# A change to a kernel

A Trainium2 kernel in Tile. Each change is traced through the code before it is run; then its result is given, and at the end why.

## The inputs

From the reference program:

~~~python
D_MODEL = 1024
BATCH = 1
SEQ = 1024
DEPTH = 1
HEAD_DIM = 64
MIX_WIDTH = D_MODEL
N_FOX_HEADS = MIX_WIDTH // (2 * HEAD_DIM)
N_SWA_HEADS = MIX_WIDTH // (2 * HEAD_DIM)
N_SWA_KV_HEADS = 2
SWA_GROUP = N_SWA_HEADS // N_SWA_KV_HEADS
WINDOW = 128
Q_BLOCK = 128
ROPE_THETA = 10000.0
N_MEM = 256
N_XATTN_HEADS = 4
XATTN_HEAD_DIM = D_MODEL // N_XATTN_HEADS
N_GROUPS = 4
EXPERTS_PER_GROUP = 8
N_EXPERTS = N_GROUPS * EXPERTS_PER_GROUP
TOP_K_IN_GROUP = 2
D_EXPERT = 512
ROW_BLOCK = 128
LN_EPS = 1e-5
FOX_W = N_FOX_HEADS * HEAD_DIM
SWA_Q_W = N_SWA_HEADS * HEAD_DIM
SWA_KV_W = N_SWA_KV_HEADS * HEAD_DIM
IN_SIZES = (FOX_W, FOX_W, FOX_W, N_FOX_HEADS, SWA_Q_W, SWA_KV_W, SWA_KV_W)
IN_PROJ_W = sum(IN_SIZES)
kernel_name = 'hybrid_fox_swa_sink_hmoe_deepnorm'
~~~

The reference program's inputs, by name, type and shape:

~~~text
x: float32 [1, 1024, 1024]
mem: float32 [1, 256, 1024]
positions: int32 [1, 1024]
w_in: float32 [1, 1024, 2312]
b_forget: float32 [1, 8]
sinks: float32 [1, 8]
w_mix_out: float32 [1, 1024, 1024]
ln_mix_g: float32 [1, 1024]
ln_mix_b: float32 [1, 1024]
w_xq: float32 [1, 1024, 1024]
w_xkv: float32 [1, 1024, 2048]
w_xout: float32 [1, 1024, 1024]
ln_x_g: float32 [1, 1024]
ln_x_b: float32 [1, 1024]
w_route_group: float32 [1, 1024, 4]
b_route_group: float32 [1, 4]
w_route_expert: float32 [1, 4, 1024, 8]
b_route_expert: float32 [1, 4, 8]
w_exp_gate: float32 [1, 32, 1024, 512]
w_exp_up: float32 [1, 32, 1024, 512]
w_exp_down: float32 [1, 32, 512, 1024]
ln_ffn_g: float32 [1, 1024]
ln_ffn_b: float32 [1, 1024]
~~~

## The kernel

This version passes the check below. Parts that the changes do not touch are left out, as marked.

~~~python
import math
from contextlib import ExitStack
import numpy as np
import concourse.bass as bass
import concourse.tile as tile
from concourse import mybir
from concourse._compat import with_exitstack
F32 = mybir.dt.float32
F32R = mybir.dt.float32r
BF16 = mybir.dt.bfloat16
I32 = mybir.dt.int32
U32 = mybir.dt.uint32
AF = mybir.ActivationFunctionType
OP = mybir.AluOpType
AX = mybir.AxisListType
P = 128
T = 1024
NT = T // P
D = 1024
ND = D // P
NEXP = 32
DE = 512
NEG = -1.0e30
ALPHA = 2.0 ** 0.25
EPS = 1e-5
GSC = 2.0 / ALPHA
SLOTS_A = 19
SLOTS = 27
CAPE = 1024
PRE = [6, 7, 8, 9, 10, 12, 16, 24]
WX = 32
RX = 17
NR = 7
COMB = [((1, 3), (3, 5), (5, 7), (7, 9)), ((1, 3), (3, 5), (5, 7), (7, 9)), ((1, 2), (2, 3), (3, 4), (4, 5)), ((0, 0), (1, 1))]
FAR = 1 << 20
LOWS = {"xl", "wol", "Al", "B0"}
LONG = {"xh", "xl", "woh", "wol", "Ah", "Al", "B0", "B1", "g2v", "b2v", "g1v", "b1v", "cs_", "cB", "rt", "fs", "zero", "wm"}
def f(ap):
    return ap.bitcast(F32)
def MANUAL(tc):
    return None
@with_exitstack
def layer(ctx, tc, xT, x, memT, pos, wqk, wv, wf, wsq, wskv, b_forget, sinks, w_out, g1, b1,
          wxkv, wxqT, wxo, g2, b2, gb2, wr, br, wgu, wd, g3, b3, invf, out, dbg=None):
    nc = tc.nc
    consts = ctx.enter_context(tc.tile_pool(name="consts", bufs=1))
    sm = ctx.enter_context(tc.tile_pool(name="small", bufs=2))
    dr = ctx.enter_context(tc.tile_pool(name="dr", bufs=1, space=bass.MemoryType.DRAM))
    pools = ExitStack()
    ps = pools.enter_context(tc.tile_pool(name="ps", bufs=1, space=bass.MemoryType.PSUM))
    psS = pools.enter_context(tc.tile_pool(name="psS", bufs=1, space=bass.MemoryType.PSUM))
    blk = ExitStack()
    s4p = ctx.enter_context(tc.tile_pool(name="s4", bufs=SLOTS))
    r0p = ctx.enter_context(tc.tile_pool(name="r0p", bufs=NR))
    s4a = pools.enter_context(tc.tile_pool(name="s4a", bufs=SLOTS_A - NR))
# ... lines 56 to 58 left out
    blk.enter_context(tc.block(schedule_with_timeline_sim=True))
    nlow = {}
    def s4(name, shape=(P, 1024), dt=F32):
        if name in LOWS:
            nlow[name] = nlow.get(name, 0) + 1
            if nlow[name] <= NR:
                return r0p.tile(list(shape), dt, tag="r0", name=name)
        if name in LONG:
            return s4a.tile(list(shape), dt, tag="s4a", name=name)
        return s4p.tile(list(shape), dt, tag="s4", name=name)
    def pw1(name, shape=(P, 512), dt=F32):
        return ps.tile(list(shape), dt, tag="w", name=name, bufs=4)
    def pS(name, shape=(P, 1024)):
        return psS.tile(list(shape), F32, tag="S", name=name, bufs=2)
    pav = pw1
    mm = nc.tensor.matmul
    def split(raw, hi, lo):
        nc.scalar.activation(hi, raw, AF.Copy)
        nc.vector.tensor_sub(lo, raw, f(hi))
    def mm3(o, ah, al, bh, bl, st, sp):
        mm(o, ah, bh, start=st, stop=False, skip_group_check=True)
        mm(o, ah, bl, start=False, stop=False, skip_group_check=True)
        mm(o, al, bh, start=False, stop=sp, skip_group_check=True)
    class Stream:
        def __init__(self, name, srcs, shape, ahead=2):
            self.name, self.srcs, self.shape, self.ahead = name, srcs, list(shape), ahead
            self.raw, self.hl = {}, {}
            self.nl = self.ns = 0
        def load(self, n):
            while self.nl < min(n, len(self.srcs)):
                r = s4(self.name + "r", self.shape)
                nc.sync.dma_start(r, self.srcs[self.nl])
                self.raw[self.nl] = r
                self.nl += 1
        def split(self, n):
            self.load(n)
            while self.ns < min(n, len(self.srcs)):
                hi, lo = s4(self.name + "h", self.shape, F32R), s4(self.name + "l", self.shape, F32R)
                split(self.raw.pop(self.ns), hi, lo)
                self.hl[self.ns] = (hi, lo)
                self.ns += 1
        def get(self, i, pre=1):
            self.split(i + 1)
            self.load(i + 1 + self.ahead)
            self.split(i + 1 + pre)
            return self.hl.pop(i)
    def weave(main, fill):
        for want in main:
            got = 0.0
            while got < want:
                c = next(fill, None)
                if c is None:
                    break
                got += c
    def drain(g):
        for _ in g:
            pass
    def bcast(name, src, pool=None, n=D, q=None):
        v_ = s4(name, (P, n)) if pool is None else pool.tile([P, n], F32, name=name)
        (q or nc.gpsimd).dma_start(v_, bass.AP(tensor=src.tensor, offset=src.offset, ap=[[0, P], [1, n]]))
        return v_
    oT_d = dr.tile([NT, P, ND, P], F32, name="oT_d")
    h1_d = dr.tile([T, D], F32, name="h1_d")
    h2_d = dr.tile([T, D], F32, name="h2_d")
    c_d = dr.tile([8, T], F32, name="c_d")
    y_d = dr.tile([2 * T, D], F32, name="y_d")
    xr, kvr = [], []
    wf_sb = consts.tile([P, ND, 32], F32, name="wf_sb")
    nc.vector.memset(wf_sb, 0.0)
    for k in range(ND):
        r, w = s4("xraw"), None
        xr.append(r)
        if k % 4 == 0:
            w = s4("wskvr", (P, 4, 256))
            kvr.append(w)
        if k == 0:
            for a in range(2):
                nc.sync.dma_start(r[:, 512 * a:512 * a + 512], xT[0][:, 512 * a:512 * a + 512])
                ks = slice(a, 1 + 3 * a)
                nc.sync.dma_start(w[:, ks], wskv[0][:, ks])
            continue
# ... lines 140 to 146 left out
    identF = consts.tile([P, P], F32, name="identF")
    nc.vector.tensor_scalar(identF, jp, 0.0, None, op0=OP.is_equal)
    identR = consts.tile([P, P], F32R, name="identR")
    nc.vector.tensor_copy(identR, identF)
    identB = consts.tile([P, P], BF16, name="identB")
    nc.vector.tensor_copy(identB, identF)
    low = consts.tile([P, P], BF16, name="low")
    nc.vector.tensor_scalar(low, jp, 0.0, None, op0=OP.is_gt)
    onesB = consts.tile([P, P], BF16, name="onesB")
    nc.vector.memset(onesB, 1.0)
    upto = consts.tile([P, P], F32, name="upto")
    nc.vector.tensor_scalar(upto, jp, 0.0, None, op0=OP.is_ge)
    onesF = consts.tile([P, P], F32, name="onesF")
    nc.vector.memset(onesF, 1.0)
    causal = consts.tile([P, P], BF16, name="causal")
    nc.vector.tensor_scalar(causal, jp, 0.0, -NEG, op0=OP.is_gt, op1=OP.mult)
    sel = consts.tile([P, 8], F32, name="sel")
# ... lines 164 to 166 left out
    SQ = Stream("wsq", [wsq[a] for a in range(4)], (P, 2, 512))
    WV = Stream("wv", [wv[h, a] for h in range(2) for a in range(2)],
                (P, 4, 256))
    QK = Stream("wqk", [wqk[i] for i in range(8)], (P, 8, P))
    WK = Stream("wk", [wxkv[c] for c in range(8)], (P, 8, P))
    WO = Stream("wo", [w_out[k] for k in range(ND)], (P, 1024))
    XQ = Stream("wxq", [wxqT[c] for c in range(8)], (P, 1024))
    WVm = Stream("wvm", [wxkv[8 + c] for c in range(8)], (P, 8, P))
    XO = Stream("wxo", [wxo[c] for c in range(8)], (P, 1024))
    ME = [Stream("mem", [memT[a] for a in range(2)], (P, 4, 256))
# ... lines 177 to 180 left out
    pi = consts.tile([P, NT], I32, name="pi")
    nc.gpsimd.dma_start(pi, pos)
    iv = consts.tile([P, 32], F32, name="iv")
    nc.gpsimd.dma_start(iv, bass.AP(tensor=invf.tensor, offset=invf.offset, ap=[[0, P], [1, 32]]))
    sinkB = consts.tile([P, 8], F32, name="sinkB")
    nc.gpsimd.dma_start(sinkB, bass.AP(tensor=sinks.tensor, offset=sinks.offset, ap=[[0, P], [1, 8]]))
    nsink = consts.tile([P, 8], F32, name="nsink")
    pf_ = consts.tile([P, NT], F32, name="pf_")
    def rotary():
# ... lines 190 to 205 left out
        sr = rt[:, 3]
        nc.vector.tensor_scalar(sr, rr, lim, -lim, op0=OP.min, op1=OP.max)
        nc.scalar.activation(sinT, sr, AF.Sin)
        nc.scalar.activation(sr, rr, AF.Sin, scale=0.5)
# ... lines 210 to 212 left out
    def masks():
        wm = s4("wm", (P, 2, 256))
        maskW, mask0 = wm[:, 0], wm[:, 1]
        nc.vector.tensor_scalar(maskW[:, 0:P], jp, 0.0, NEG, op0=OP.is_le, op1=OP.mult)
        nc.vector.tensor_scalar(maskW[:, P:], jp, 0.0, NEG, op0=OP.is_gt, op1=OP.mult)
        nc.vector.tensor_scalar(mask0[:, 0:P], jp, 0.0, NEG, op0=OP.is_gt, op1=OP.mult)
        nc.vector.memset(mask0[:, P:], NEG)
        return maskW, mask0
    KV = [pS("pkv", (P, 4, 256)) for _ in range(2)]
    pf = [pw1("pf") for _ in range(2)]
    xh, xl, wk_h, wk_l = [], [], [], []
    for k in range(ND):
        h_, l_ = s4("xh", dt=F32R), s4("xl", dt=F32R)
        xh.append(h_)
        xl.append(l_)
        if k % 4 == 0:
            w_h, w_l = s4("wskvh", (P, 4, 256), F32R), s4("wskvl", (P, 4, 256), F32R)
            wk_h.append(w_h)
            wk_l.append(w_l)
        if k == 0:
            for a in range(2):
                c, ks = slice(512 * a, 512 * a + 512), slice(a, 1 + 3 * a)
                split(xr[k][:, c], h_[:, c], l_[:, c])
                split(kvr[0][:, ks], w_h[:, ks], w_l[:, ks])
# ... lines 237 to 240 left out
        for t in range(NT):
            ts = slice(t * P, t * P + P)
            mm3(KV[t // 4][:, t % 4], h_[:, ts], l_[:, ts], wk_h[k // 4][:, k % 4], wk_l[k // 4][:, k % 4],
                k == 0 and t % 2 == 0, k == ND - 1)
# ... lines 245 to 258 left out
    KH = [s4("KH", dt=F32R) for _ in range(2)]
    KL = [s4("KL", dt=F32R) for _ in range(2)]
    Vs = s4("Vs", (P, NT, P))
    def rope_(o, z, n, t):
        t2 = s4("t2", (P, n, 2, 32))
        z4 = z.rearrange("p (h a d) -> p h a d", a=2, d=32)
        o4 = o.rearrange("p (h a d) -> p h a d", a=2, d=32)
        cb = cosT[:, t, None, :].to_broadcast([P, 2 * n, 32])
        sb = sinT[:, t, None, :].to_broadcast([P, n, 32])
        nc.vector.tensor_mul(o.rearrange("p (h d) -> p h d", d=32), z.rearrange("p (h d) -> p h d", d=32), cb)
        nc.vector.tensor_mul(t2[:, :, 0], z4[:, :, 1], sb)
        nc.vector.tensor_mul(t2[:, :, 1], z4[:, :, 0], sb)
        nc.gpsimd.tensor_sub(o4[:, :, 0], o4[:, :, 0], t2[:, :, 0])
        nc.gpsimd.tensor_add(o4[:, :, 1], o4[:, :, 1], t2[:, :, 1])
# ... lines 273 to 292 left out
    def k_flip(b, nk):
        ts = slice(4 * b * P, (4 * b + 4) * P)
        for a in range(4):
            pt = pw1("ptk", (P, 4, P), F32R)
            for t in range(4):
                nc.tensor.transpose(pt[:, t], nk[a // 2][:, t, a % 2].rearrange("p a d -> p (a d)"), identR)
            src = f(pt.rearrange("p t c -> p (t c)"))
            if a < 2:
                nc.vector.tensor_copy(KH[a][:, ts], src)
            else:
                nc.scalar.activation(KL[a - 2][:, ts], src, AF.Copy)
            yield
# ... lines 305 to 315 left out
        ns = s4("ns", (P, 8, 2, 64), F32R)
# ... lines 317 to 320 left out
    def q_flip(t):
        n2 = qst[t].rearrange("p h a d -> p h (a d)")
        qs_t = s4("qsw", (P, 8, P), F32R)
        for b in range(2):
            pt = pw1("ptq", (P, 4, P), F32R)
            for a in range(4):
                nc.tensor.transpose(pt[:, a], n2[:, 4 * b + a], identR)
            if b:
                nc.vector.tensor_copy(qs_t[:, 4:8], f(pt))
            else:
                nc.scalar.activation(qs_t[:, 0:4], f(pt), AF.Copy)
        qst[t] = qs_t
    V = {}
    def v_proj(half, t):
        if t % 4 == 0:
            V[half, t // 4] = s4("V", (P, 4, 256))
        pv = pw1("pv", (P, 256))
        ts = slice(t * P, t * P + P)
        for k in range(ND):
            h_, l_ = WV.hl[2 * half + k // 4]
            mm3(pv, xh[k][:, ts], xl[k][:, ts], h_[:, k % 4], l_[:, k % 4], k == 0, k == ND - 1)
            yield 328
        nc.scalar.activation(V[half, t // 4][:, t % 4], pv, AF.Copy)
    def swa_main():
        st = {}
        def score(t, g):
            if g == 0:
                q_flip(t)
            keys = slice(max(t - 1, 0) * P, max(t - 1, 0) * P + 256)
            S = pS("Ss", (P, 4, 256))
            for j in range(4):
                mm(S[:, j], qst[t][:, 4 * g + j], KH[g][:, keys], start=j % 2 == 0, stop=False,
                   skip_group_check=True)
                mm(S[:, j], qst[t][:, 4 * g + j], KL[g][:, keys], start=False, stop=True,
                   skip_group_check=True)
            st[t, g] = S
        def soft1(t, g):
            S = st[t, g]
            m_ = sm.tile([P, 4], F32, name="m_")
# ... lines 360 to 363 left out
            es = sm.tile([P, 4], F32, name="es")
            nc.vector.tensor_sub(es, m_, nsink[:, 4 * g:4 * g + 4])
            nc.scalar.activation(es, es, AF.Exp)
            l_ = sm.tile([P, 4], F32, name="l_")
# ... lines 368 to 372 left out
        def soft2(t, g):
            p_, l_, es = st[t, g]
            nc.vector.tensor_add(l_, l_, es)
            nc.vector.reciprocal(l_, l_)
            for j in range(4):
                nc.vector.tensor_scalar(p_[:, j], p_[:, j], l_[:, j:j + 1], None, op0=OP.mult)
        def flip(t, g):
            p_ = st[t, g][0]
            pw = s4("ptw", (P, 2, 512))
            for kb in range(2 if t else 1):
                pt = pw1("ptp", (P, 4, P))
                for j in range(4):
                    nc.tensor.transpose(pt[:, j], p_[:, j, kb * P:kb * P + P], identF)
                if kb:
                    nc.vector.tensor_copy(pw[:, kb], pt.rearrange("p a b -> p (a b)"))
                else:
                    nc.scalar.activation(pw[:, kb], pt.rearrange("p a b -> p (a b)"), AF.Copy)
            st[t, g] = pw
        def value(t):
            av = pw1("avs")
            nk = 2 if t else 1
            for kb in range(nk):
                for g in range(2):
                    mm(av[64 * g:64 * g + 64, :], Vs[:, max(t - 1, 0) + kb, 64 * g:64 * g + 64],
                       st[t, g][:, kb], start=kb == 0, stop=kb == nk - 1, skip_group_check=True)
            o_ = sm.tile([P, 4, P], F32, name="osw", tag="o2k")
            nc.scalar.activation(o_.rearrange("p a b -> p (a b)"), av, AF.Copy)
            nc.gpsimd.dma_start(oT_d[t][:, 4:8, :], o_)
# ... lines 401 to 416 left out
    def with_flips(g, f_):
        for n, c in enumerate(g):
            yield c
            if n % 2:
                next(f_, None)
# ... lines 422 to 462 left out
    def run_sums():
        lf, pre = fox_c
        pc_ = pw1("pcs", (P, 8 * NT))
        mm(pc_, upto, lf.rearrange("p h t -> p (h t)"), start=True, stop=False)
        mm(pc_, onesF, pre.rearrange("p h t -> p (h t)"), start=False, stop=True)
        cs1 = sm.tile([P, 8 * NT], F32, name="cs1")
        nc.vector.tensor_copy(cs1, pc_)
        pt = pw1("pcT", (8 * NT, P))
        nc.tensor.transpose(pt, cs1, identF)
        cs2 = sm.tile([8 * NT, P], F32, name="cs2")
        nc.vector.tensor_copy(cs2, pt)
        nc.gpsimd.dma_start(c_d.rearrange("h (t p) -> (h t) p", p=P), cs2)
    def fox_proj(p, res):
        QS = []
# ... lines 477 to 490 left out
        KS = [s4("KS", (P, T), F32R) for _ in range(2)]
# ... lines 492 to 504 left out
        CB = [bcast("cB", c_d[2 * p + h, :]) for h in range(2)]
        res.append((QS, KS, K2, CB))
    def fox_main(p, QS, KS, K2, CB, scale):
        st, PT = {}, {}
        def score(i, h):
# ... lines 510 to 512 left out
            S = pS("S")
# ... lines 514 to 523 left out
            m_ = sm.tile([P, 1], F32, name="fm")
# ... lines 525 to 527 left out
            l_ = sm.tile([P, 1], F32, name="fl")
            nc.scalar.activation(p_[:, 0:n], S[:, 0:n], AF.Exp, bias=m_, scale=-1.0, accum_out=l_)
            st[i, h] = (p_, l_)
        def soft2(i, h):
            n = (i + 1) * P
            p_, l_ = st[i, h]
            nc.vector.reciprocal(l_, l_)
            nc.vector.tensor_scalar(p_[:, 0:n], p_[:, 0:n], l_, None, op0=OP.mult)
# ... lines 536 to 551 left out
        def value(i2):
# ... lines 553 to 563 left out
            o_ = sm.tile([P, 2, P], F32, name="ofx", tag="o2k")
# ... lines 565 to 595 left out
    def fill2():
        yield from fill1()
        yield from fox_proj(0, res)
# ... lines 599 to 611 left out
    nhalf = consts.tile([P, 1], F32, name="nhalf")
    nc.vector.memset(nhalf, -0.5)
    def norm1(y, res_, o):
        nc.vector.scalar_tensor_tensor(o, res_, ALPHA, y, op0=OP.mult, op1=OP.add)
        st6 = sm.tile([P, 2, 6], F32, name="st6")
        for a in range(2):
            nc.vector.bn_stats(st6[:, a], o[:, a * 512:a * 512 + 512])
        mv = sm.tile([P, 2], F32, name="mv")
        nc.vector.bn_aggr(mv, st6)
        rs = sm.tile([P, 1], F32, name="rs")
        nc.gpsimd.tensor_scalar(rs, mv[:, 1:2], EPS, None, op0=OP.add)
        nc.gpsimd.tensor_tensor(rs, rs, nhalf, op=OP.pow)
        return mv, rs
    def norm2(t_, mv, rs, g, b, o):
        nc.vector.scalar_tensor_tensor(t_, t_, mv[:, 0:1], g, op0=OP.subtract, op1=OP.mult)
        nc.vector.scalar_tensor_tensor(o, t_, rs, b, op0=OP.mult, op1=OP.add)
# ... lines 628 to 630 left out
    def ld_o(t):
        if t < NT:
            raw_o[t] = s4("ot", (P, ND, P))
            nc.sync.dma_start(raw_o[t], oT_d[t])
    def ld_x(t):
        if t < NT:
            raw_x[t] = s4("xt")
            nc.sync.dma_start(raw_x[t], x[t * P:t * P + P, :])
    def sp_o(t):
        if t < NT:
            a, b = s4("oh", (P, ND, P), F32R), s4("ol", (P, ND, P), F32R)
            split(raw_o.pop(t), a, b)
            o_hl[t] = (a, b)
    h1T, h1s = {}, {}
    def h1_flip(t):
        h1 = h1s.pop(t)
        h1T[t] = s4("h1t", (P, ND, P))
        for n in range(2):
            pt = pw1("pth", (P, 4, P))
            for j in range(4):
                nc.tensor.transpose(pt[:, j], h1[:, (4 * n + j) * P:(4 * n + j + 1) * P], identF)
            if n:
                nc.vector.tensor_copy(h1T[t][:, 4:8], pt)
            else:
                nc.scalar.activation(h1T[t][:, 0:4], pt, AF.Copy)
    h1s2 = {}
    def h1_split(t):
        if t < NT:
            h1s2[t] = s4("h1h", (P, ND, P), F32R), s4("h1l", (P, ND, P), F32R)
            split(h1T.pop(t), *h1s2[t])
    XSPLIT = {6: 1, 7: 2}
# ... lines 662 to 710 left out
    for _ in range(7):
# ... lines 712 to 716 left out
    def x_flip(t):
        p8 = pxs.pop(t).rearrange("p a (c b) -> p (a c) b", b=P)
        th, tl = s4("Pxh", (P, 8, P), F32R), s4("Pxl", (P, 8, P), F32R)
        for n in range(2):
            pt = pw1("ptx", (P, 4, P))
            for j in range(4):
                nc.tensor.transpose(pt[:, j], p8[:, 4 * n + j], identF)
            split(pt, th[:, 4 * n:4 * n + 4], tl[:, 4 * n:4 * n + 4])
        pTx[t] = (th, tl)
    zero = s4("zero")
    nc.vector.memset(zero, 0.0)
    for t in range(NT):
# ... lines 729 to 732 left out
        S = pS("Sx", (P, 4, 256))
# ... lines 734 to 738 left out
        m_ = sm.tile([P, 4], F32, name="xm")
# ... lines 740 to 742 left out
        l_ = sm.tile([P, 4], F32, name="xl_")
# ... lines 744 to 750 left out
        if t == NT - 3:
            ME[1].load(2)
        if t == NT - 2:
            WVm.load(2)
            ME[1].split(2)
            WVm.split(1)
    Bh, Bl = {}, {}
    def b_main():
        m_ = [ME[1].get(0), ME[1].get(1)]
        for h in range(4):
            vh, vl = s4("vh", (P, 2, 256), F32R), s4("vl", (P, 2, 256), F32R)
            for c in range(2):
                hi, lo = WVm.get(2 * h + c)
                if c == 0:
                    XO.load(2 * h + 2)
                pk = pw1("pvm", (P, 256))
                for k in range(ND):
# ... lines 768 to 770 left out
                yield 2600
            ws = [XO.get(2 * h, pre=1), XO.get(2 * h + 1, pre=0)]
            for n in range(2):
                Bh[h, n], Bl[h, n] = s4(f"B{n}", (P, 2, 512), F32R), s4(f"B{n}", (P, 2, 512), F32R)
            for mb in range(2):
                ms = slice(mb * P, mb * P + P)
                for n in range(2):
                    cs = slice(n * 512, n * 512 + 512)
                    pb = pw1("pb")
                    for c in range(2):
# ... lines 781 to 792 left out
    gb_sb = consts.tile([P, 2, ND], F32, name="gb_sb")
    nc.gpsimd.dma_start(gb_sb, gb2)
    br40 = consts.tile([P, 40], F32, name="br40")
# ... lines 796 to 798 left out
    wg = consts.tile([P, ND, 80], F32, name="wg")
# ... lines 800 to 807 left out
    csn = consts.tile([P, 40], F32, name="csn")
    nc.vector.tensor_scalar(csn, pgb[:, 0:40], -1.0, None, op0=OP.mult)
    nc.vector.tensor_add(br40, br40, pgb[:, 40:80])
    i36 = consts.tile([P, 36], I32, name="i36")
    nc.gpsimd.iota(i36, pattern=[[1, 36]], base=0, channel_multiplier=0)
    base = consts.tile([P, 36], F32, name="base")
    nc.vector.tensor_scalar(base[:, 0:4], i36[:, 0:4], 1024.0, None, op0=OP.mult)
    nc.vector.tensor_scalar(base[:, 4:36], i36[:, 4:36], -4.0, 1024.0, op0=OP.add, op1=OP.mult)
    tok = consts.tile([P, NT], I32, name="tok")
    nc.gpsimd.iota(tok, pattern=[[P, NT]], base=0, channel_multiplier=1)
    M36 = consts.tile([P, NT, 36], BF16, name="M36")
    Mc = consts.tile([P, NT + 1, 36], BF16, name="Mc")
    nc.vector.memset(Mc[:, 0], 0.0)
    prow = consts.tile([P, NT, 8], I32, name="prow")
# ... lines 822 to 824 left out
    asg = consts.tile([P, NT, 2, 2], I32, name="asg")
# ... lines 826 to 829 left out
    rec_d = dr.tile([NEXP * CAPE, 2], I32, name="rec_d")
    grec_d = dr.tile([32 * T, 8], I32, name="grec_d")
# ... lines 832 to 835 left out
    io_i = consts.tile([P, P], I32, name="io_i")
    nc.gpsimd.iota(io_i, pattern=[[1, P]], base=1, channel_multiplier=0)
    io1 = consts.tile([P, P], BF16, name="io1")
    nc.vector.tensor_copy(io1, io_i)
    tokc = consts.tile([P, NT, 2], BF16, name="tokc")
# ... lines 841 to 844 left out
    acc2 = consts.tile([P, 2, 2], F32, name="acc2")
    nc.vector.memset(acc2, 0.0)
    xg2 = []
    def first_rows():
        ig = consts.tile([P, 2], I32, name="ig")
        nc.vector.scalar_tensor_tensor(ig, acc2[:, :, 1], float(P), acc2[:, :, 0], op0=OP.mult, op1=OP.add)
        for c in range(2):
            x_ = s4("xg")
            i_ = nc.gpsimd.indirect_dma_start(
                out=x_, out_offset=None, in_=h2_d,
                in_offset=bass.IndirectOffsetOnAxis(ap=ig[:, c:c + 1], axis=0))
            xg2.append((x_, i_.ins.name))
    lgt = consts.tile([P, 2, 40], F32, name="lgt")
    oh2 = [consts.tile([P, 2, 64], F32, name=f"oh2{a}") for a in "ab"]
    for o_ in oh2:
        nc.vector.memset(o_, 0.0)
    io32 = consts.tile([P, 32], F32, name="io32")
    nc.vector.tensor_copy(io32, i36[:, 0:32])
    rts = {}
    def route_a(t, pl):
# ... lines 865 to 868 left out
        m8 = sm.tile([P, 2, 8], F32, name="m8")
        i8 = sm.tile([P, 2, 8], U32, name="i8")
        q_ = sm.tile([P, 8], F32, name="rq")
        nc.vector.max(m8[:, 0], lg[:, 0:8])
        nc.vector.max_index(i8[:, 0], m8[:, 0], lg[:, 0:8])
        goh = sm.tile([P, 4], F32, name="goh")
        nc.vector.tensor_tensor(goh, io32[:, 0:4], i8[:, 0, 0:1].to_broadcast([P, 4]), op=OP.not_equal)
        el = sm.tile([P, 32], F32, name="el")
        nc.vector.scalar_tensor_tensor(el.rearrange("p (g e) -> p g e", e=8),
                                       goh[:, :, None].to_broadcast([P, 4, 8]), NEG,
                                       lg[:, 8:40].rearrange("p (g e) -> p g e", e=8),
                                       op0=OP.mult, op1=OP.add)
        nc.vector.max(m8[:, 1], el)
        nc.vector.max_index(i8[:, 1], m8[:, 1], el)
        oh12 = oh2[t % 2][:, :, 0:32]
# ... lines 884 to 891 left out
        _, _, m8, q_ = rts[t][:4]
# ... lines 893 to 904 left out
    def route_b(t, first=False):
# ... lines 906 to 908 left out
        vs = sm.tile([P, 2], F32, name="vs")
        nc.vector.scalar_tensor_tensor(vs, pr[:, 4:6], 1.0, M36[:, t, 4:6], op0=OP.add, op1=OP.mult)
        oh = sm.tile([P, 2, P], BF16, name="oh")
        nc.vector.tensor_tensor(oh, io1[:, None, :].to_broadcast([P, 2, P]),
                                vs[:, :, None].to_broadcast([P, 2, P]), op=OP.is_equal)
        rk = sm.tile([P, 36], F32, name="rk")
        rts[t] += (rk, oh)
        if first:
            rows2(t)
            first_rows()
            gates_(t)
        nc.vector.tensor_add(rk, pr, base)
    def rows2(t):
        oh = rts[t][-1]
        po = pav("po", (P, 2, 2))
        for c in range(2):
            mm(po[:, c], oh[:, c], tokc[:, t], start=True, stop=True)
        nc.vector.tensor_add(acc2, acc2, po)
    def route_c(t):
        if t < NT - 1:
            rows2(t)
        goh, oh12, _, _, rk, _ = rts.pop(t)
        nc.vector.tensor_mul(oh12, oh12, rk[:, None, 4:36].to_broadcast([P, 2, 32]))
        with nc.allow_low_precision(reason="a whole number below 2^24 and zeros"):
            nc.vector.tensor_reduce(prow[:, t, 1:3], oh12, axis=AX.X, op=OP.add)
        new = []
        for c in (1, 2):
            new.append(nc.gpsimd.indirect_dma_start(
                out=rec_d, out_offset=bass.IndirectOffsetOnAxis(ap=prow[:, t, c:c + 1], axis=0),
                in_=asg[:, t, c - 1], in_offset=None))
        gp = sm.tile([P, 3], I32, name="gp")
        o_ = oh2[t % 2]
        nc.vector.tensor_mul(o_[:, 0, 39:64:8], goh, rk[:, 0:4])
        with nc.allow_low_precision(reason="a whole number below 2^24 and zeros"):
            nc.vector.tensor_reduce(gp[:, 0:1], o_[:, :, 7:64:8], axis=AX.XY, op=OP.add)
        nc.vector.tensor_scalar(gp[:, 1:2], gp[:, 0:1], P - 1, 3,
                                op0=OP.bitwise_and, op1=OP.logical_shift_left)
        nc.vector.tensor_scalar(gp[:, 2:3], gp[:, 0:1], 7, 7,
                                op0=OP.logical_shift_right, op1=OP.bitwise_and)
        nc.vector.tensor_scalar(gp[:, 0:1], gp[:, 0:1], 31 * T, None, op0=OP.bitwise_and)
        nc.vector.tensor_tensor(gp[:, 0:1], gp[:, 0:1], gp[:, 1:2], op=OP.bitwise_or)
        nc.vector.tensor_tensor(gp[:, 0:1], gp[:, 0:1], gp[:, 2:3], op=OP.bitwise_or)
        new.append(nc.gpsimd.indirect_dma_start(
            out=grec_d, out_offset=bass.IndirectOffsetOnAxis(ap=gp[:, 0:1], axis=0),
            in_=prow[:, t, :], in_offset=None))
        for i_ in new:
            for j_ in scat:
                tc.declare_no_dep(i_.ins, j_.ins, reason="distinct slots")
            scat.append(i_)
    order = list(range(4))
    for g in range(3):
        for k in range(4):
            order += [8 * g + 4 + k, 8 * g + 8 + k]
    order = order[:20] + [20, 21, 24, 22, 23] + list(range(25, 32))
    order = order[:20] + [20, 21, 24, 22, 25, 26, 27, 28, 29, 30, 23, 31]
    assert sorted(order) == list(range(NEXP)) and order[-1] == NEXP - 1
    WG = {}
    def ld_w(e, ks, q=None, alloc=s4):
        if e < NEXP:
            for k in ks:
                w_ = alloc("wgu" if k < ND else "wd")
                i_ = (q or nc.sync).dma_start(w_, wgu[e, k * P:k * P + P].rearrange("p a c -> p (a c)") if k < ND
                                       else wd[e, (k - ND) * P:(k - ND + 1) * P])
                if (e, k) == (order[PRE[-1] // 12], PRE[-1] % 12):
                    tc.add_manual_dep(i_.ins, xg2[1][1], mybir.DependencyInfo(
                        mybir.DependencyClass.Sync, mybir.DependencyReason.DATA), reason="order")
                WG[e, k] = w_
    todo = [(s, k) for s in range(NEXP) for k in range(12)]
    def r0_(name):
        return r0p.tile([P, 1024], F32, tag="r0", name=name)
    def ld_ws(n):
        while NEXP * 12 - len(todo) < n and todo:
            s, k = todo.pop(0)
            i = 12 * s + k - RX
            if 0 <= i < 3 * (NR + SLOTS) and i % (NR + SLOTS) < NR:
                ld_w(order[s], [k], alloc=r0_)
            else:
                ld_w(order[s], [k])
    hrs = {}
    def ld_h1(t):
        if t < NT:
            hrs[t] = s4("hr")
            nc.sync.dma_start(hrs[t], h1_d[t * P:t * P + P, :])
    uT, stats = {}, {}
    def u_flip(t, n):
        u = nst[t][0]
        if n == 0:
            uT[t] = s4("uT", (P, ND, P))
        pt = pw1("pt2", (P, 4, P))
        for j in range(4):
            nc.tensor.transpose(pt[:, j], u[:, (4 * n + j) * P:(4 * n + j + 1) * P], identF)
        nc.scalar.activation(uT[t][:, 4 * n:4 * n + 4], pt, AF.Copy)
    def logits(t):
        pl = pw1("pl", (P, 40))
        u = uT.pop(t)
        for k in range(ND):
            mm(pl, u[:, k], wg[:, k, 0:40], start=k == 0, stop=k == ND - 1)
        return pl
    HALF = [slice(0, 512), slice(512, 1024)]
    nst = {}
    def norm_pre(t, py, a):
        c = HALF[a]
        if a == 0:
            nst[t] = s4("h2"), sm.tile([P, 2, 6], F32, name="st6")
        h2, st6 = nst[t]
        nc.vector.scalar_tensor_tensor(h2[:, c], hrs[t][:, c], ALPHA, py[a], op0=OP.mult, op1=OP.add)
        nc.vector.bn_stats(st6[:, a], h2[:, c])
    def norm_stats(t):
        hrs.pop(t)
        mv = sm.tile([P, 2], F32, name="mv")
        nc.vector.bn_aggr(mv, nst[t][1])
        rs = sm.tile([P, 1], F32, name="rs")
        nc.gpsimd.tensor_scalar(rs, mv[:, 1:2], EPS, None, op0=OP.add)
        nc.gpsimd.tensor_tensor(rs, rs, nhalf, op=OP.pow)
        stats[t] = mv, rs
    def norm_post(t):
        h2 = nst.pop(t)[0]
        mv, rs = stats[t]
        for c in HALF:
            nc.vector.scalar_tensor_tensor(h2[:, c], h2[:, c], mv[:, 0:1], g2v[:, c], op0=OP.subtract, op1=OP.mult)
        for c in HALF:
            nc.vector.scalar_tensor_tensor(h2[:, c], h2[:, c], rs, b2v[:, c], op0=OP.mult, op1=OP.add)
        (nc.gpsimd if t < NT - 1 else nc.scalar).dma_start(h2_d[t * P:t * P + P, :], h2)
# ... lines 1032 to 1034 left out
    for t in range(NT):
        th, tl = pTx.pop(t)
        py = [pS("py2")[:, 0:512] for _ in range(2)]
        ld_h1(t + 1)
        for n in range(2):
            c = HALF[n]
            for k in range(8):
                mm3(py[n], th[:, k], tl[:, k], Bh[k // 2, n][:, k % 2], Bl[k // 2, n][:, k % 2], k == 0, k == 7)
                if (n, k) == (0, 1) and t > 0:
                    u_flip(t - 1, 1)
                    norm_post(t - 1)
                if (n, k) == (0, 3) and t > 0:
                    route_a(t - 1, logits(t - 1))
                    gates_(t - 1)
                if (n, k) == (1, 0):
                    norm_pre(t, py, 0)
                if (n, k) == (1, 2) and t > 0:
                    route_b(t - 1)
                if (n, k) == (1, 3):
                    u_flip(t, 0)
                if (n, k) == (1, 4) and t > 0:
                    route_c(t - 1)
                if (n, k) == (1, 5) and t + 1 < NT:
                    x_flip(t + 1)
        norm_pre(t, py, 1)
# ... lines 1060 to 1071 left out
    route_a(NT - 1, logits(NT - 1))
    route_b(NT - 1, first=True)
    route_c(NT - 1)
    pc = pw1("pc", (P, 36))
    mm(pc, onesB, Mc[:, NT], start=True, stop=True)
    cnt = consts.tile([P, 36], I32, name="cnt")
    nc.vector.tensor_copy(cnt, pc)
    cls = consts.tile([1, NEXP + 1], I32, name="cls")
    nc.vector.tensor_scalar(cls[:, 0:NEXP], cnt[0:1, 4:36], 1, 0, op0=OP.subtract, op1=OP.max)
    nc.vector.tensor_scalar(cls[:, 0:NEXP], cls[:, 0:NEXP], 2 * P - 1, None, op0=OP.min)
    nc.vector.tensor_scalar(cls[:, 0:NEXP], cls[:, 0:NEXP], 5, None, op0=OP.arith_shift_right)
    ov = sm.tile([1, 2], F32, name="ov")
    nc.vector.tensor_reduce(ov[:, 0:1], pc[0:1, 4:36], axis=AX.X, op=OP.max)
    nc.vector.tensor_reduce(ov[:, 1:2], pc[0:1, 0:3], axis=AX.X, op=OP.max)
    nc.vector.scalar_tensor_tensor(cls[:, NEXP:NEXP + 1], ov[:, 0:1], 2.0, ov[:, 1:2], op0=OP.mult, op1=OP.max)
    tail.close()
    blk.close()
    pools.close()
    m4p = ctx.enter_context(tc.tile_pool(name="m4", bufs=1, reuse_waits="tile"))
    psm = ctx.enter_context(tc.tile_pool(name="psm", bufs=1, space=bass.MemoryType.PSUM, reuse_waits="tile"))
    def pm(name, shape, bufs):
        return psm.tile(list(shape), F32, tag=name, name=name, bufs=bufs)
    def m4(name, tag, bufs, shape=(P, 1024), dt=F32):
        return m4p.tile(list(shape), dt, tag=tag, name=name, bufs=bufs)
    kinds = {k_: n for n, k_ in enumerate(
        [("t", r0) for r0 in (0, 64, 96, 128, 160, 192)] + [("y", 0), ("y", P)])}
    gkinds = {k_: n for n, k_ in enumerate((a, r0) for a in "AB" for r0 in (0, 64, P, P + 64))}
    ri = m4("ri", "xo", 1, (NEXP, 2, 2 * P, 2), I32)
    nc.gpsimd.dma_start(ri[:, 0].rearrange("p c o -> p (c o)"),
# ... lines 1101 to 1106 left out
    idx = consts.tile([P, len(kinds), NEXP], I32, name="idx")
    gts = consts.tile([P, 8, NEXP], I32, name="gts")
    ra, rg = rt_[:, 0], rt_[:, 1]
    for q in range(4):
        rows = slice(32 * q, 32 * q + 32)
        for k0, k1, b0 in ((0, 1, 0), (1, 6, 2)) if q == 0 else ((0, 1, 1), (5, 6, 7)) if q == 1 else ():
            nc.vector.tensor_scalar(idx[rows, k0:k1], ra[:, b0:b0 + k1 - k0], 1, None, op0=OP.arith_shift_right)
# ... lines 1114 to 1116 left out
    def ix(key, e):
        return idx[:, kinds[key], e:e + 1]
    def gx(key, e):
        return gts[:, gkinds[key], e:e + 1].bitcast(F32)
    ET = mybir.EngineType
    def free(i_, keys):
        for k_ in keys:
            tc.declare_no_dep(i_.ins, group=k_, reason="distinct rows")
    def gather(dst, src, ix_, lim):
        return nc.gpsimd.indirect_dma_start(
            out=dst, out_offset=None, in_=src, in_offset=bass.IndirectOffsetOnAxis(ap=ix_, axis=0),
            bounds_check=lim, oob_is_err=False)
    def xp(xg, xt_, r0, n, part):
        rows = slice(r0, r0 + n)
        pt = pm("w", (P, 4, n), 4)
        for j in range(4):
            c = 4 * part + j
            nc.tensor.transpose(pt[:, j], xg[rows, c * P:c * P + P], identF[rows, rows])
        dst = xt_[:, 4 * part:4 * part + 4, rows]
        if part:
            nc.vector.tensor_copy(dst, pt)
        else:
            nc.scalar.activation(dst, pt, AF.Copy)
    class Unit:
        def __init__(self, R, e, gate, xrow, r0, y):
            self.R, self.e, self.gate, self.xrow, self.r0, self.y = R, e, gate, xrow, r0, y
        def up(self, xt_, r0, k):
            R, e = self.R, self.e
# ... lines 1145 to 1157 left out
        def flip(self):
            nb = 2 if self.R == 64 else 1
            pt = pm("w", (P, nb, P), 4)
            for c in range(nb):
                nc.tensor.transpose(pt[:, c], self.a[:, c * P:c * P + P], identF)
            self.aT = m4("aT", "aT", 2, (P, nb, P))
            nc.scalar.activation(self.aT, pt, AF.Copy)
        def down(self):
            R, e = self.R, self.e
            n = P // R
            w = D // n
            self.py = py = pm("pyd", (P, w), 2)
            for c in range(4):
                lt = self.aT[:, c % 2, 64 * (c // 2):64 * (c // 2) + 64] if R == 64 else \
                    self.aT[:, 0, 32 * c:32 * c + 32]
                for h in range(n):
                    mm(py[R * h:R * h + R], lt, WG[e, ND + c][:, h * w:h * w + w],
                       start=c == 0, stop=c == 3, skip_group_check=True)
        def store(self):
            R, e = self.R, self.e
            n = P // R
            w = D // n
            to = slice(self.r0, self.r0 + R)
            for h in range(n):
                rows, c = slice(R * h, R * h + R), slice(h * w, h * w + w)
                nc.vector.scalar_tensor_tensor(self.y[to, c], self.py[rows], self.gate[rows], self.xrow[to, c],
                                               op0=OP.mult, op1=OP.add)
    def scatter(e, y, dst):
        i_ = nc.gpsimd.indirect_dma_start(
            out=y_d, out_offset=bass.IndirectOffsetOnAxis(ap=dst, axis=0),
            in_=y, in_offset=None, bounds_check=2 * T - 1, oob_is_err=False)
        free(i_, [f"y{g}" for g in range(4)] + [f"c{g}" for g in range(4) if g != e // 8])
        tc.add_to_no_dep_group(f"y{e // 8}", i_.ins)
    PEN, ACT_, DVE_, POOL = ET.PE, ET.Activation, ET.DVE, ET.Pool
    EW = [PEN, ACT_, DVE_, POOL]
    gra = m4("gra", "gra", 1, (P, 5, 8, 8), I32)
    cb = {}
    def gra_load(a, b, to, q):
        q.dma_start(gra[:, to:to + b - a].rearrange("p g j c -> p g (j c)"),
                    grec_d.rearrange("(g p j) c -> p g (j c)", p=P, j=8)[:, a:b])
    fi = consts.tile([P, 2, 2, 4], I32, name="fi")
    own = idx[:, kinds["y", 0]:kinds["y", 0] + 2, 7:NEXP:8]
    nc.vector.tensor_scalar(fi[:, 0], own, 1, None, op0=OP.arith_shift_right)
    nc.vector.tensor_scalar(fi[:, 1], own, 1, None, op0=OP.bitwise_xor)
    def fx(n, b, e):
        return fi[:, n, b, e // 8:e // 8 + 1]
    def y_gather(r_, ix_, g):
        i_ = gather(r_, y_d, ix_, 2 * T - 1)
        free(i_, [f"y{a}" for a in range(4) if a != g])
        tc.add_to_no_dep_group(f"c{g}", i_.ins)
    def comb_load(g, j, row=None):
        cb[g, j] = r0, r1 = [r0_(n) for n in ("r0", "r1")]
        gr = gra[:, g if row is None else row, j]
        for r_, c in ((r0, 5), (r1, 6)):
            y_gather(r_, gr[:, c:c + 1], g)
    def ln(t_):
        n = t_.shape[0]
        st6 = sm.tile([P, 2, 6], F32, name="st6")
        for a in range(2):
            nc.vector.bn_stats(st6[0:n, a], t_[:, a * 512:a * 512 + 512])
        mv = sm.tile([P, 2], F32, name="mv")
        nc.vector.bn_aggr(mv[0:n], st6[0:n])
        return mv[0:n]
    def ln_out(t_, mv, o_, ix_, again=False):
        n = t_.shape[0]
        rs = sm.tile([P, 1], F32, name="rs")[0:n]
        nc.gpsimd.tensor_scalar(rs, mv[:, 1:2], EPS * GSC * GSC, None, op0=OP.add)
        nc.gpsimd.tensor_tensor(rs, rs, nhalf[0:n], op=OP.pow)
        norm2(t_, mv, rs, g3v[0:n], b3v[0:n], o_)
        i_ = nc.gpsimd.indirect_dma_start(
            out=out, out_offset=bass.IndirectOffsetOnAxis(ap=ix_, axis=0),
            in_=o_, in_offset=None, bounds_check=T - 1, oob_is_err=False)
        if not again:
            free(i_, ["out"])
            tc.add_to_no_dep_group("out", i_.ins)
    def comb_a(g, j):
        r0, r1 = cb[g, j]
        nc.vector.tensor_add(r0, r0, r1)
        cb[g, j] = r0, r1, ln(r0)
    def comb_b(g, j, row=None):
        r0, r1, mv = cb.pop((g, j))
        ln_out(r0, mv, r1, gra[:, g if row is None else row, j, 0:1], row is not None)
    def comb_ab(g, j):
        comb_a(g, j)
        comb_b(g, j)
    CE = [ET.DVE, ET.Pool, ET.Activation]
    def comb_rest(g, j0, n_g):
        for j in range(j0, 9):
            if j < 8:
                when(n_g > j * P if j > j0 else None, comb_load, g, j)
            if j > j0:
                when(n_g > (j - 1) * P if j - 1 > j0 else None, comb_ab, g, j - 1)
    def when(cond, fn, *a):
        if cond is None:
            fn(*a)
        else:
            with tc.If(cond):
                fn(*a)
    def block(e, n_e, j):
        iw = sm.tile([P, 4, 2], I32, name="iw")
        r0 = e * CAPE + j * P
# ... lines 1259 to 1270 left out
        for u in range(2):
            with tc.If(n_e > j * P + 64 * u):
                un = Unit(64, e, iw[:, 2 + u, 1:2].bitcast(F32), xo, 64 * u, y_)
                for k in range(ND):
# ... lines 1275 to 1279 left out
    def overflow():
        for e in range(NEXP):
            n_e = nc.values_load(cnt[0:1, 4 + e:5 + e], engines=EW, min_val=0, max_val=T)
            with tc.If(n_e > 2 * P):
                ld_w(e, range(12), nc.gpsimd)
                for j in range(0 if e % 8 == 7 else 2, T // P):
                    with tc.If(n_e > j * P):
                        block(e, n_e, j)
        for g in range(4):
            for row, c in ((g, g), (4, 4 + 8 * g + 7)):
# ... lines 1290 to 1292 left out
                for j in range(8):
                    with tc.If(n_g > j * P):
                        comb_load(g, j, row)
                        comb_a(g, j)
                        comb_b(g, j, row)
    xgs, xts, ns = {}, {}, {}
    def ld_g(s):
        if s < NEXP:
            e = order[s]
            ns[s] = nc.values_load(cnt[0:1, 4 + e:5 + e], engines=[POOL], min_val=0, max_val=T)
            if s < 2:
                xgs[s] = xg2[s][0]
                return
            xgs[s] = m4("xg", "xg", 3)
            gather(xgs[s][0:64], h2_d, idx[0:64, kinds["t", 0], e:e + 1], T - 1)
            with tc.If(ns[s] > 64):
                gather(xgs[s][64:96], h2_d, ix(("t", 64), e)[0:32], T - 1)
                with tc.If(ns[s] > 96):
                    gather(xgs[s][96:128], h2_d, ix(("t", 96), e)[0:32], T - 1)
    def nxt(s, part):
        if s < NEXP:
            xp(xgs[s], xts[s], 0, 64, part)
    def units(s, c):
        e = order[s]
        n = c // 2 + 1
        Rs = [64] * (n - 1) + [64 if c % 2 else 32]
        ks = [("A" if R == 64 else "B", 64 * i) for i, R in enumerate(Rs)]
        ys = [m4("y_", "y_", 2) for _ in range(0, n, 2)]
        us = [Unit(R, e, gx(k_, e), xgs[s] if i < 2 else xos[s], 64 * (i % 2), ys[i // 2])
              for i, (R, k_) in enumerate(zip(Rs, ks))]
        xo_ = m4("xoT", "xoT", 1, (P, ND, P)) if n > 2 else None
        src = [(xts[s], 0), (xts[s], 64), (xo_, 0), (xo_, 64)]
        def down(u):
            i = us.index(u)
            b, rows = i // 2, slice(0, 64 * (i % 2) + u.R)
            if e % 8 == 7:
                r_, to = fr[s][b], slice(u.r0, u.r0 + u.R)
                nc.vector.tensor_add(r_[to], r_[to], u.xrow[to])
                u.xrow = r_
            u.down()
            u.store()
            if i % 2 or i == n - 1:
                if e % 8 == 7:
                    y_ = ys[b][rows]
                    ln_out(y_, ln(y_), r_[rows], fx(0, b, e)[rows])
                else:
                    scatter(e, ys[b][rows], ix(("y", P * b), e)[rows])
        for b in range(0, n, 2):
            ws = us[b:b + 2]
            if b:
                down(us[0])
                us[1].flip()
                for part in range(2):
                    xp(xos[s], xo_, 0, sum(Rs[2:]), part)
            for j in range(ND + 4 * len(ws) - 4):
                for i, u in enumerate(ws):
                    k = j - 4 * i
                    if 0 <= k < ND:
                        u.up(*src[b + i], k)
                        if u is us[-1] and n > 1 and k in (3, 5):
                            nxt(s + 1, k // 4)
                if j < 2 and n > 1 and b == 0:
                    xp(xgs[s], xts[s], 64, Rs[1], j)
                if j == 2 and b and n == 4:
                    down(us[1])
                if j == 9:
                    ws[0].flip()
        if n > 1:
            down(us[-2])
        else:
            nxt(s + 1, 0)
            nxt(s + 1, 1)
        us[-1].flip()
        down(us[-1])
    xos = {}
    fr = {}
    def ld_fr(s):
        if s < NEXP and order[s] % 8 == 7:
            e = order[s]
            assert not any(a // 8 == e // 8 for a in order[s - 1:s] + order[s + 1:])
            fr[s] = [r0_("fr") for _ in range(2)]
            y_gather(fr[s][0], fx(1, 0, e), e // 8)
            with tc.If(ns[s] > P):
                y_gather(fr[s][1], fx(1, 1, e), e // 8)
    def step(s):
        e = order[s]
        if s + 1 < NEXP:
            xts[s + 1] = m4("xgT", "xgT", 2, (P, ND, P))
        xos[s] = m4("xo", "xo", 1)
        with tc.If(ns[s] > P):
            gather(xos[s][0:32], h2_d, ix(("t", P), e)[0:32], T - 1)
            with tc.If(ns[s] > P + 32):
                gather(xos[s][32:64], h2_d, ix(("t", P + 32), e)[0:32], T - 1)
                with tc.If(ns[s] > P + 64):
                    gather(xos[s][64:128], h2_d, ix(("t", P + 64), e)[0:64], T - 1)
        cl = nc.values_load(cls[0:1, e:e + 1], engines=EW, min_val=0, max_val=7)
        for c in tc.Switch({q: cl for q in EW}, 8):
            units(s, c)
    first, last, ng = {}, {}, {}
    def at(d, s, *job):
        d.setdefault(s, []).append(job)
    for g, ds in enumerate(COMB):
        s0 = max(order.index(8 * g + k) for k in range(7)) + 1
        for j, (d0, d1) in enumerate(ds):
            at(first, s0 + d0, "load", g, j)
            at(last, s0 + d1, "ab", g, j)
    def jobs(d, s):
        for kind, g, j in d.get(s, ()):
            if g not in ng:
                ng[g] = nc.values_load(cnt[0:1, g:g + 1], engines=CE, min_val=0, max_val=T)
            fn = {"load": comb_load, "ab": comb_ab}[kind]
            when(ng[g] > j * P, fn, g, j)
    ctx.enter_context(tc.manual_schedule())
    ld_g(0)
    ld_g(1)
    ld_ws(WX)
    g3v, b3v = bcast("g3v", g3, m4p, q=nc.sync), bcast("b3v", b3, m4p, q=nc.sync)
    gra_load(0, 4, 0, nc.sync)
    xts[0] = m4("xgT", "xgT", 2, (P, ND, P))
    nxt(0, 0)
    nxt(0, 1)
    ld_ws(36)
    for s in range(NEXP):
        ld_g(s + 2)
        jobs(first, s)
        ld_fr(s + 1)
        step(s)
        ld_ws(12 * (s + 4))
        jobs(last, s)
    for s in range(NEXP, NEXP + 4):
        jobs(first, s)
        jobs(last, s)
    when(ng[3] > 2 * P, comb_rest, 3, 2, ng[3])
    ov = nc.values_load(cls[0:1, NEXP:NEXP + 1], engines=EW, min_val=0, max_val=2 * T)
    with tc.If(ov > 4 * P):
        overflow()
_INVF = (10000.0 ** (-np.arange(32, dtype=np.float64) / 32)).astype(np.float32)
def layout(i):
# ... lines 1431 to 1439 left out
    for j in range(4):
        for g in range(2):
            r = 512 + (g * 4 + j) * 64
            rows.append(wo[r:r + 64])
    wo = np.concatenate(rows).reshape(8, 128, 1024)
    wre = a(i["w_route_expert"])[0]
# ... lines 1446 to 1462 left out
def kernel(**inputs):
# ... lines 1464 to 1469 left out
    for name, v in layout(inputs).items():
        v = np.ascontiguousarray(v)
        arrays[f"in_{name}_dram"] = v
        args.append(nc.dram_tensor(f"in_{name}_dram", v.shape, _mybir.dt.from_np(v.dtype), kind="ExternalInput").ap())
    out = nc.dram_tensor("out_0_dram", (1024, 1024), _mybir.dt.float32, kind="ExternalOutput").ap()
    with _tile.TileContext(nc) as tc:
        layer(tc, *args, out)
    r = _run(nc, [arrays], core_ids=[0])
    return r.results[0]["out_0_dram"].reshape(1, 1024, 1024)
~~~

## The check

Each version is built for the chip and then run in the instruction-level simulator with its race detector on. The run must end, and the outputs must be finite and agree with the reference within bounds. A version can fail by a data race, a semaphore race, a deadlock, NaN or inf, wrong values, a read of memory that it has not written, or a refusal by the build. The simulator fills memory that was never written with NaN and refuses most reads of bytes that still belong to an earlier tile. Tile gives a tile its slot at its first write; tiles of one tag take their slots in the order in which the code first writes them, while other ready work may be reordered; a deadlock over slots is found when the kernel is built.

## Change 1, to the kernel above

~~~diff
--- before.py
+++ after.py
@@ -31,7 +31,8 @@
 WX = 32
 RX = 17
 NR = 7
-COMB = [((1, 3), (3, 5), (5, 7), (7, 9)), ((1, 3), (3, 5), (5, 7), (7, 9)), ((1, 2), (2, 3), (3, 4), (4, 5)), ((0, 0), (1, 1))]
+COMB = [((10, 12), (12, 14), (14, 16), (16, 18)), ((18, 20), (19, 21), (20, 22), (21, 23)),
+        ((25, 26), (26, 27), (27, 28), (28, 29)), ((30, 31), (31, 32))]
 FAR = 1 << 20
 LOWS = {"xl", "wol", "Al", "B0"}
 LONG = {"xh", "xl", "woh", "wol", "Ah", "Al", "B0", "B1", "g2v", "b2v", "g1v", "b1v", "cs_", "cB", "rt", "fs", "zero", "wm"}
@@ -955,12 +956,8 @@
             for j_ in scat:
                 tc.declare_no_dep(i_.ins, j_.ins, reason="distinct slots")
             scat.append(i_)
-    order = list(range(4))
-    for g in range(3):
-        for k in range(4):
-            order += [8 * g + 4 + k, 8 * g + 8 + k]
-    order = order[:20] + [20, 21, 24, 22, 23] + list(range(25, 32))
-    order = order[:20] + [20, 21, 24, 22, 25, 26, 27, 28, 29, 30, 23, 31]
+    order = [0, 1, 2, 3, 4, 8, 5, 9, 6, 10, 7, 11, 12, 16, 13, 17, 14, 18, 19, 20, 24, 21, 25, 22, 26, 23,
+             27, 28, 29, 30, 15, 31]
     assert sorted(order) == list(range(NEXP)) and order[-1] == NEXP - 1
     WG = {}
     def ld_w(e, ks, q=None, alloc=s4):
@@ -1321,14 +1318,18 @@
         us = [Unit(R, e, gx(k_, e), xgs[s] if i < 2 else xos[s], 64 * (i % 2), ys[i // 2])
               for i, (R, k_) in enumerate(zip(Rs, ks))]
         xo_ = m4("xoT", "xoT", 1, (P, ND, P)) if n > 2 else None
+        rs_ = [fr.get(s), ys[-1]]
+        if e % 8 == 7 and n > 2:
+            y_gather(ys[1], fx(1, 1, e), e // 8)
         src = [(xts[s], 0), (xts[s], 64), (xo_, 0), (xo_, 64)]
         def down(u):
             i = us.index(u)
             b, rows = i // 2, slice(0, 64 * (i % 2) + u.R)
             if e % 8 == 7:
-                r_, to = fr[s][b], slice(u.r0, u.r0 + u.R)
-                nc.vector.tensor_add(r_[to], r_[to], u.xrow[to])
-                u.xrow = r_
+                r_, to = rs_[b], slice(u.r0, u.r0 + u.R)
+                x_ = u.xrow if b else r_
+                nc.vector.tensor_add(x_[to], r_[to], u.xrow[to])
+                u.xrow = x_
             u.down()
             u.store()
             if i % 2 or i == n - 1:
@@ -1370,10 +1371,8 @@
         if s < NEXP and order[s] % 8 == 7:
             e = order[s]
             assert not any(a // 8 == e // 8 for a in order[s - 1:s] + order[s + 1:])
-            fr[s] = [r0_("fr") for _ in range(2)]
-            y_gather(fr[s][0], fx(1, 0, e), e // 8)
-            with tc.If(ns[s] > P):
-                y_gather(fr[s][1], fx(1, 1, e), e // 8)
+            fr[s] = r0_("fr")
+            y_gather(fr[s], fx(1, 0, e), e // 8)
     def step(s):
         e = order[s]
         if s + 1 < NEXP:
@@ -1392,10 +1391,10 @@
     def at(d, s, *job):
         d.setdefault(s, []).append(job)
     for g, ds in enumerate(COMB):
-        s0 = max(order.index(8 * g + k) for k in range(7)) + 1
-        for j, (d0, d1) in enumerate(ds):
-            at(first, s0 + d0, "load", g, j)
-            at(last, s0 + d1, "ab", g, j)
+        assert ds[0][0] > max(order.index(8 * g + k) for k in range(7))
+        for j, (s0, s1) in enumerate(ds):
+            at(first, s0, "load", g, j)
+            at(last, s1, "ab", g, j)
     def jobs(d, s):
         for kind, g, j in d.get(s, ()):
             if g not in ng:
~~~

### Trace

1. The hunks in order.
 - `COMB` now holds absolute steps (load, ab) instead of offsets. It touches tag "r0" (7 slots) and the dicts `first`/`last`.
 - `order` becomes a literal list. It touches weight loads, `ns`, `xgs`, and the finishing step of each expert with `e % 8 == 7`.
 - `units` gets `rs_ = [fr.get(s), ys[-1]]`. For n > 2 a `y_gather` goes into `ys[1]` (tag "y_", 2 slots), and `down` adds into `x_`.
 - `ld_fr` takes one r0 tile instead of two and drops the `tc.If(ns[s] > P)` gather.
 - The table loop uses an assert and the absolute numbers.

2. The order list. Positions 0..11 are 0,1,2,3,4,8,5,9,6,10,7,11; 12..19 are 12,16,13,17,14,18,19,20; 20..31 are 24,21,25,22,26,23,27,28,29,30,15,31. That is 32 distinct values ending in 31, so the sorted assert holds. `order[0:3]` is still 0,1,2, so `first_rows` (experts 0 and 1) and `order[PRE[-1] // 12]` = `order[2]` keep their meaning.

3. The neighbour assert in `ld_fr`.
 - Expert 7 sits at s=10 after expert 10, and nothing of group 0 follows.
 - Expert 23 sits at 25 after 26, and 27.. and 15, 31 follow.
 - Expert 15 sits at 30 between 30 and 31.
 - Expert 31 sits at 31 after 15.
 All four pass. `ld_fr(s + 1)` runs before `step(s)`. The last siblings are 6 at 8, 22 at 23, 14 at 16 and 30 at 29, and the fr gathers are issued in trips 9, 24, 29 and 30. Every sibling's scatter is therefore written before the gather, and `free(i_, [f"y{a}" for a in range(4) if a != g])` keeps the same-group edge.

4. The COMB assert: 10 > 8, 18 > 16, 25 > 23, 30 > 29. It holds. Is a comb before expert 15's step wrong for group 1? Tokens with expert 8g+7 are finished by that expert's own `ln_out`. Before the change, 23 stood at 30 while group 2's comb began at 25 (22 at 23, `s0` = 24), so the comb never needed the eighth expert's rows. The last ab is at 32, and the closing loop runs to 35. `ng[3]` is set at trip 30, before `comb_rest`.

5. r0 slots: could seven be exceeded? Weights take r0 where i = 12s+k−17 satisfies i % 34 < 7 and i < 102. The third round covers positions 85..91, all read in step 7, so from trip 8 the tag is free. Live tiles by trip:
 - s=9: fr, 1.
 - s=10: group 0 j0 plus fr, 3.
 - s=12, 14, 16: two pairs, 4.
 - s=18: group 0 j3 and group 1 j0, 4.
 - s=19: 4.
 - s=20: j0, j1, j2 of group 1, 6, until ab at its end.
 - s=21: j1, j2, j3, 6.
 - s=22, 23: 4, then 2.
 - s=24: fr, 1. s=25: 3. s=26..28: 4.
 - s=29: group 2 j3 plus fr, 3.
 - s=30: group 3 j0, fr of 15, fr of 31, 4.
 - s=31: j0, j1, fr, 5.
 `comb_rest` holds at most two pairs beyond what remains. The peak of 6 is under `NR = 7`, so no wait for a slot depends on later code.

6. Indices in `units`. n = c // 2 + 1 gives 1..4, and `ys` has one tile for n ≤ 2, two for n = 3 or 4. For n ≤ 2, b is only 0 and `rs_[1]` is never used. For n > 2, `ys[-1]` is `ys[1]`. `fr.get(s)` is None only for experts outside `e % 8 == 7`, where `down` does not touch `rs_`.

7. b = 0: `x_ = r_`, so the add, `u.xrow` and the output tile `r_[rows]` are as before.

8. b = 1, case c = 6: Rs = [64,64,64,32]. The gather writes `ys[1]`. `xp(xos[s], xo_, 0, 96, part)` reads `xos` before either second-block `down` in the code. Then `tensor_add(x_[to], r_[to], u.xrow[to])` writes `xos[0:64]` in place from the same bytes. `store` puts py·gate + xos into `ys[1][0:64]`, after the gathered value was consumed. Unit 3 does rows 64..95; its gathered rows are untouched by unit 2's store. Rows of `xos` are present: n_e > 192 brings 64:128. The operands all start at the same partition in SBUF, which the DVE takes.

9. Output of b = 1: `ln_out(y_, ln(y_), r_[rows], ...)` now has y_ and o_ on the same bytes. In `norm2` the second `scalar_tensor_tensor` then has input `t_` and output `o` identical. Would that spoil values? The Trainium skill's vector page warns of partially overlapping operands in the 2-port modes of single-source ops. This overlap is exact and the op has two tensor inputs, so each element is read before its own write. Statistics are already in `mv`. The values are right.

10. Padding rows. `fx(1, 1, e)` past the count is out of bounds, and those rows keep what the slot held. The same rows are skipped by `fx(0, b, e)` on output, and the norm is per row. By step 10 both y_ slots have held earlier results, so the bytes are not virgin where earlier units reached them.

11. Slots of "y_". The first write of `ys[1]` now precedes that of `ys[0]`, and both live together: 2 of 2 slots. The gather waits for the previous unit's scatter, which is issued earlier on Pool; `ys[0]`'s store waits likewise. Nothing that releases them comes later in the code, so there is no cycle.

12. A sharper question: the gather is declared free of groups y{a}, and the slot's previous reader is a scatter in such a group (step s−1 is of another group by step 3). Does the declaration also remove the reuse wait? Slot reuse goes through the release of the old tile, which depends on all accessors, not through a pairwise edge on `y_d`; and `m4p` is built with `reuse_waits="tile"`. The scatter's read is thus finished before the gather writes. This rests on the release being distinct from the freed edge. It matters at run time only for an eighth expert with more than 128 tokens, against a mean of 64.

13. The gather inside `tc.Switch`: Pool is in `EW`, and `scatter` already issues an indirect DMA there. Dropping the `ns[s] > P` gate loses nothing, since n > 2 means n_e > 128, as cls = (n_e−1) >> 5 ≥ 4.

14. Weighing: asserts, slots, order of y rows and in-place arithmetic all close. The riskiest access is the gather into `ys[1]` over the previous unit's scatter source, closed by the tile release on all accessors. The forecast is a pass, with a data race there as the main remaining chance.

Verdict before the run: it passes the check (chance of passing: 77 in 100).

### Result

The version passed the check.

## Why change 1 passed

A near version deadlocked:

~~~text
DeadlockException: Deadlock detected!
Tile fr_44076 (needed by I-43672, BassTileSwitchBlock from kernel.py::1388) is waiting for a slot of tag 'r0' of pool 'r0p' (bufs=7); only 4 of that tag's slots are held (by fr_42485, fr_43641, r0_43633, r1_43634), but this control-flow block can't start until as many are free as its body uses.
If the tiles on a line above must be live at the same time, raise bufs= for their tag or give some of them another tag.
  line 1474, in kernel: with _tile.TileContext(nc) as tc:
~~~

From that version to this one:

~~~diff
--- before.py
+++ after.py
@@ -1319,8 +1319,7 @@
               for i, (R, k_) in enumerate(zip(Rs, ks))]
         xo_ = m4("xoT", "xoT", 1, (P, ND, P)) if n > 2 else None
-        rs_ = [fr.get(s)]
+        rs_ = [fr.get(s), ys[-1]]
         if e % 8 == 7 and n > 2:
-            rs_.append(r0_("fr"))
-            y_gather(rs_[1], fx(1, 1, e), e // 8)
+            y_gather(ys[1], fx(1, 1, e), e // 8)
         src = [(xts[s], 0), (xts[s], 64), (xo_, 0), (xo_, 64)]
         def down(u):
@@ -1329,6 +1328,7 @@
             if e % 8 == 7:
                 r_, to = rs_[b], slice(u.r0, u.r0 + u.R)
-                nc.vector.tensor_add(r_[to], r_[to], u.xrow[to])
-                u.xrow = r_
+                x_ = u.xrow if b else r_
+                nc.vector.tensor_add(x_[to], r_[to], u.xrow[to])
+                u.xrow = x_
             u.down()
             u.store()
~~~

The easiest place to break was the second residual tile of an expert with `e % 8 == 7` and more than 128 tokens, because `units` runs inside `tc.Switch`. The deciding rule comes from the message: the block "can't start until as many are free as its body uses".

The near version wrote `rs_.append(r0_("fr"))` there, taking tag 'r0' inside the block. The four named holders match trip 30: the `fr` tiles of experts 15 and 31, and the `r0`, `r1` pair of group 3, j = 0. Only 3 of 7 slots were free. The four cases with n > 2 (c = 4 to 7) each create one such tile, so a need of four is likely; the message gives no count. None of the four could be released first: 15's `fr` is read inside the block, 31's in the next step, and the pair by the `ab` job of trip 31.

`y_gather(ys[1], fx(1, 1, e), e // 8)` removes this demand. `ys` uses tag "y_", whose tiles, outside `overflow`, are created and last read within one `units` call, so none is held across the Switch. In the earlier kernel both `fr` tiles were made in `ld_fr`, before the block. The values survive because `x_ = u.xrow if b else r_` moves the residual into `xos` before `store` overwrites `ys[1]`.

On a chip. No chip run of this version is shown, and a pass in the simulator leaves that open.

The trace in hindsight. The forecast was right. Steps 5 and 8 stand: the r0 count and the order of add and `store`. Step 5's four live tiles at trip 30 match the message's four holders, though neither it nor step 11 asked what the Switch needs before it starts.

Steps 11 and 12 are false for expert 31: "the slot's previous reader is a scatter" (step 11: "the previous unit's scatter"). There the previous expert is 15, which ends in `ln_out`: its first y_ tile is read by `norm2`, a second one by the DMA to `out`. Step 14 repeats the scatter claim. The run bears on the doubt over reuse waits only if an expert with `e % 8 == 7` drew more than 128 tokens in it, which is not shown. Step 10's claim about unwritten rows rested on a guess about earlier units, and it did not weigh the simulator's refusal of bytes that still belong to an earlier tile.

To carry over. When a tile's allocation moves into a `tc.Switch` or `tc.If` body and slots of its tag are held across that block, check whether the rest cover what all its bodies use, not only the peak of live tiles.
